# A change to a kernel

A Trainium2 kernel in Tile. Each change is traced through the code before it is run; then its result is given, and at the end why.

## The inputs

From the reference program:

~~~python
D_MODEL = 1024
BATCH = 1
SEQ = 1024
DEPTH = 2
D_MIX = 2 * D_MODEL
W_POOL = D_MIX // 4
W_FFT = D_MIX // 4
W_SSD = D_MIX // 4
W_ATTN = D_MIX - W_POOL - W_FFT - W_SSD
POOL_WINDOWS = (2, 4, 8, 16)
POOL_GC = W_POOL // len(POOL_WINDOWS)
SSD_HEAD_DIM = 64
SSD_HEADS = W_SSD // SSD_HEAD_DIM
SSD_GROUPS = 2
SSD_STATE = 128
CONV_K = 4
CONV_LEFT = 2
CONV_CH = W_SSD + 2 * SSD_GROUPS * SSD_STATE
CHUNK = 128
HEAD_DIM = 64
N_Q_HEADS = W_ATTN // HEAD_DIM
N_KV_HEADS = 2
Q_PER_KV = N_Q_HEADS // N_KV_HEADS
KV_W = N_KV_HEADS * HEAD_DIM
ROPE_AXIS_DIM = HEAD_DIM // 2
ROPE_THETA = 10000.0
GRID_W = 64
BLOCK_Q = CHUNK
N_META = 16
META_PAD = (-N_META) % CHUNK
NORM_EPS = 1e-6
SPLIT_SIZES = (W_POOL, W_POOL, W_FFT, W_FFT, CONV_CH, W_SSD, 2 * SSD_HEADS, W_ATTN, KV_W, KV_W, W_ATTN)
IN_COLS = sum(SPLIT_SIZES)
kernel_name = "hybrid_pool_fourier_ssd_gqa_encoder"
_drawn_inputs = setup_inputs
def setup_inputs(seed: int = 0) -> dict:
    key = jax.random.key(seed)
    ks = jax.random.split(key, 16)
    f32 = jnp.float32
    nrm = lambda k, shape, s: jax.random.normal(k, shape, f32) * s
    x = nrm(ks[0], (BATCH, SEQ, D_MODEL), 1.0)
    meta_tokens = nrm(ks[1], (N_META, D_MODEL), 1.0)
    norm_w = 1.0 + nrm(ks[2], (DEPTH, D_MODEL), 0.02)
    w_in = nrm(ks[3], (DEPTH, D_MODEL, IN_COLS), D_MODEL ** -0.5)
    w_out = nrm(ks[4], (DEPTH, D_MIX, D_MODEL), D_MIX ** -0.5)
    pool_w = nrm(ks[5], (DEPTH, len(POOL_WINDOWS), POOL_GC, POOL_GC), POOL_GC ** -0.5)
    pool_scale = 1.0 + nrm(ks[6], (DEPTH, W_POOL), 0.02)
    fourier_w = nrm(ks[7], (DEPTH, W_FFT, W_FFT), W_FFT ** -0.5)
    conv_w = nrm(ks[8], (DEPTH, CONV_K, CONV_CH), CONV_K ** -0.5)
    conv_b = nrm(ks[9], (DEPTH, CONV_CH), 0.02)
    dt0 = jnp.exp(jax.random.uniform(ks[10], (DEPTH, 2, SSD_HEADS), f32, np.log(1e-3), np.log(1e-1)))
    dt_bias = dt0 + jnp.log(-jnp.expm1(-dt0))
    a_log = jnp.log(jax.random.uniform(ks[11], (DEPTH, 2, SSD_HEADS), f32, 1.0, 16.0))
    d_skip = 1.0 + nrm(ks[12], (DEPTH, SSD_HEADS), 0.1)
    ssd_norm_w = 1.0 + nrm(ks[13], (DEPTH, W_SSD), 0.02)
    q_norm_w = 1.0 + nrm(ks[14], (DEPTH, HEAD_DIM), 0.02)
    k_norm_w = 1.0 + nrm(ks[15], (DEPTH, HEAD_DIM), 0.02)
    return {"x": x, "meta_tokens": meta_tokens, "norm_w": norm_w, "w_in": w_in, "w_out": w_out,
            "pool_w": pool_w, "pool_scale": pool_scale, "fourier_w": fourier_w,
            "conv_w": conv_w, "conv_b": conv_b, "dt_bias": dt_bias, "a_log": a_log,
            "d_skip": d_skip, "ssd_norm_w": ssd_norm_w, "q_norm_w": q_norm_w, "k_norm_w": k_norm_w}
def setup_inputs(seed=0):
    import zlib
    import numpy as np
    out = dict(_drawn_inputs(seed))
    spreads = {}
    factors = {'pool_scale': 8.0, 'conv_b': 2.744, 'ssd_norm_w': 4.53, 'q_norm_w': 8.0, 'k_norm_w': 8.0}
    for name, (base, spread) in spreads.items():
        noise = np.random.default_rng([zlib.crc32(name.encode()), seed]).standard_normal(out[name].shape)
        drawn = base * np.exp(spread * noise) if base else spread * noise
        out[name] = __import__('jax').numpy.asarray(drawn.astype(out[name].dtype))
    for name, factor in factors.items():
        out[name] = (out[name] * factor).astype(out[name].dtype)
    return out
~~~

## The kernel

This version passes the check below. Parts that the changes do not touch are left out, as marked.

~~~python
from contextlib import ExitStack
from inspect import isgenerator
from itertools import islice
import numpy as np
import concourse.bass as bass
import concourse.tile as tile
from concourse import mybir
from concourse._compat import with_exitstack
F32 = mybir.dt.float32
F32R = mybir.dt.float32r
AF = mybir.ActivationFunctionType
ALU = mybir.AluOpType
AX = mybir.AxisListType
PSUM = bass.MemoryType.PSUM
DRAM = bass.MemoryType.DRAM
D = 1024
SEQ = 1024
NM = 16
L = NM + SEQ
DEPTH = 2
EPS = 1e-6
CH = [(0, 348), (348, 346), (694, 346)]
SLOT = 1056
QC = 104
NQ = L // QC
KN = 116
KTS = [(k, min(KN, L - k)) for k in range(0, L, KN)]
HALF = L // 2
FT = [(0, 36), (36, 164), (164, 266), (265, 393), (393, 521)]
WINDOWS = (2, 4, 8, 16)
T_UP, T_GP, T_FA, T_FB, T_GF, T_XBC, T_Z, T_Q, T_K, T_V, T_GA = 0, 4, 8, 10, 12, 16, 24, 28, 32, 33, 34
NT = 38
V_NW, V_PS, V_CW, V_CB, V_SN, V_DS, V_QN, V_KN, V_DTB, V_AL = 0, 8, 12, 44, 52, 56, 60, 61, 62, 63
NV = 64
C_ID, C_BLK, C_MF, C_MB, C_RC, C_RC_END = 0, 128, 256, 360, 464, 464 + 96
NC = C_RC_END
@with_exitstack
def hybrid_trunk(ctx: ExitStack, tc: tile.TileContext, io, out, depth=DEPTH):
    nc = tc.nc
    const = ctx.enter_context(tc.tile_pool(name="const", bufs=1))
    bigp = ctx.enter_context(tc.tile_pool(name="bigp", bufs=1))
    wp = ctx.enter_context(tc.tile_pool(name="wp", bufs=2))
    smp = ctx.enter_context(tc.tile_pool(name="smp", bufs=2))
    psp = ctx.enter_context(tc.tile_pool(name="psp", bufs=2, space=PSUM))
    drp = ctx.enter_context(tc.tile_pool(name="drp", bufs=1, space=DRAM))
    ct = const.tile([128, NC], F32, name="ct")
    nc.sync.dma_start(ct, io["consts"])
    vecs = const.tile([128, DEPTH * NV], F32, name="vecs")
    nc.sync.dma_start(vecs, io["vecs"])
    ident = ct[:, C_ID:C_ID + 128]
    blk = ct[:, C_BLK:C_BLK + 128]
    ones = const.tile([128, 128], F32, name="ones")
    nc.vector.memset(ones, 1.0)
    epst = const.tile([128, 1], F32, name="epst")
    nc.vector.memset(epst, EPS)
    FW, TW = 17, 20
    NBIG, NBB = 30, 5
    WB = (4, 5)
    PB, KB, NPF, NACC = 2, 3, 14, 4
    SPARE = (('xx', 'xx', 'mm'), ('sc', 'sc', 'mm'), ('xx', 'mm', 'xx'), ('xx', 'sc', 'xx'))
    GK = 2
    FB = (5, 5, 4, 1, 4, 1, 6, 9)
    GA = (22, 23, 22, 13)
    PS, WF = 60, 1.5
    FK, GP = 3, 24
    FN = (9, 17, 17, 16, 27)
    PC = 8 // GK
    TP = 0
    FO = 'UPFDCCCCCRCCCZ'
    GF = 0
    LS = 38
    OS = (7, 8)
    PN, PG = ((8, 2, 8), (2, 2, 8)), ((0, 2, 4, 6), (0, 3, 6), (1, 3, 5))
    uid = [0]
    def nm(s):
        uid[0] += 1
        return f"{s}{uid[0]}"
    def big(dt=F32):
        return bigp.tile([128, SLOT], dt, name=nm("big"), tag="big", bufs=NBIG)
    SMB = {"n": 6, "s": 4}
    def sm(tag="n", dt=F32):
        pool = phase["p"] if tag == "q" else smp
        return pool.tile([128, 348], dt, name=nm("sm" + tag), tag="sm" + tag, bufs=phase["q"] if tag == "q" else SMB[tag])
    phase = {}
    def chunk_tile(tag, dt=F32):
        return phase["p"].tile([128, 348], dt, name=nm(tag), tag=tag, bufs=NPF if tag == "pf" else PB)
    def bb():
        return phase["p"].tile([128, 8 * QC], F32, name=nm("bb"), tag="bb", bufs=NBB)
    PSB = {"mm": 2, "sc": 1, "pv": 1, "xx": 1}
    turn = dict.fromkeys(PSB, 0)
    def ps(tag):
        ring = [tag] * PSB[tag] + [x for x, t in zip(("y0", "y1", "y2"), phase["spare"]) if t == tag]
        turn[tag] = (turn[tag] + 1) % len(ring)
        x = ring[turn[tag]]
        return psp.tile([128, 512], F32, name=nm("ps" + x), tag=x, bufs=PSB.get(x, 1))
    def f(ap):
        return ap.bitcast(F32)
    def split(hi, lo, src):
        nc.scalar.copy(hi, src)
        nc.vector.tensor_tensor(lo, src, f(hi), op=ALU.subtract)
    def mm3(out_ps, ah, al, bh, bl, start, stop):
        nc.tensor.matmul(out_ps, ah, bh, start=start, stop=False)
        nc.tensor.matmul(out_ps, ah, bl, start=False, stop=False)
        nc.tensor.matmul(out_ps, al, bh, start=False, stop=stop)
    def rstd(ssum, cw, n, tag="n"):
        lt = sm(tag)
        nc.scalar.activation(lt[:, :cw], ssum, AF.Ln, bias=epst, scale=1.0 / n)
        y = sm(tag)
        nc.scalar.activation(y[:, :cw], lt[:, :cw], AF.Exp, scale=-0.5)
        u = sm(tag)
        nc.scalar.activation(u[:, :cw], y[:, :cw], AF.Square)
        nc.vector.scalar_tensor_tensor(u[:, :cw], ssum, n * EPS, u[:, :cw], op0=ALU.add, op1=ALU.mult)
        nc.vector.tensor_scalar(u[:, :cw], u[:, :cw], -0.5 / n, 1.5, op0=ALU.mult, op1=ALU.add)
        nc.vector.tensor_tensor(y[:, :cw], y[:, :cw], u[:, :cw], op=ALU.mult)
        return y
# ... lines 116 to 118 left out
    s0.raws = {}
    def vec(l, col, n=1):
        return vecs[:, l * NV + col:l * NV + col + n]
    def load_h(s, src, ci):
        c0, cw = CH[ci]
        for d in range(8):
            nc.sync.dma_start(s.h[d][:, c0:c0 + cw], src(d, ci))
    def prenorm(l, s, ci):
        if ci == 0:
            s.hh = [big(F32R) for _ in range(8)]
            s.hl = [big(F32R) for _ in range(8)]
        c0, cw = CH[ci]
        ss = ps("xx")
        n = PN[l][ci]
        for i in range(n):
            eng = (nc.gpsimd, nc.vector)[i % 2]
            for d in range(i, 8, n):
                sq = sm()
                nc.scalar.activation(sq[:, :cw], s.h[d][:, c0:c0 + cw], AF.Square)
                if d == i:
                    acc = sq
                else:
                    eng.tensor_tensor(acc[:, :cw], acc[:, :cw], sq[:, :cw], op=ALU.add)
            nc.tensor.matmul(ss[:, :cw], ones, acc[:, :cw], start=(i == 0), stop=(i == n - 1))
        yield
        rs = rstd(ss[:, :cw], cw, D)
        yield
        for d in range(8):
            t = sm()
            hi, lo = s.hh[d][:, c0:c0 + cw], s.hl[d][:, c0:c0 + cw]
            nc.vector.scalar_tensor_tensor(t[:, :cw], s.h[d][:, c0:c0 + cw], vec(l, V_NW + d), rs[:, :cw], op0=ALU.mult, op1=ALU.mult)
            nc.scalar.copy(hi, t[:, :cw])
            (nc.gpsimd if d in PG[ci] else nc.vector).tensor_tensor(lo, t[:, :cw], f(hi), op=ALU.subtract)
            if d % 2:
                yield
    def wsplit(raws, cols=128):
        r = []
        for raw in raws:
            wh = wp.tile([128, 4, 128], F32R, name=nm("wh"), tag="wh", bufs=WB[1])
            wl = wp.tile([128, 4, 128], F32R, name=nm("wl"), tag="wl", bufs=WB[1])
            split(wh[:, :, :cols], wl[:, :, :cols], raw)
            r += [(wh[:, k, :cols], wl[:, k, :cols]) for k in range(4)]
        return r
    def wraw(src, cols=128):
        w = wp.tile([128, 4, 128], F32, name=nm("wr"), tag="wr", bufs=WB[0])
        nc.sync.dma_start(w[:, :, :cols], src)
        return w[:, :, :cols]
    def proj(s, w, evac, cols=128, ch=CH):
        for ci, (c0, cw) in enumerate(ch):
            p = ps("mm")
            for k in range(8):
                mm3(p[:cols, :cw], *w[k], s.hh[k][:, c0:c0 + cw], s.hl[k][:, c0:c0 + cw], k == 0, k == 7)
                if k % GK == GK - 1 and k < 7:
                    yield
            late = evac(ci, c0, cw, p[:cols, :cw])
            late = late if isgenerator(late) else iter(())
            next(late, None)
            yield
            yield from late
    def win_raw(l, t):
        return [wraw(io["w1"][l, t, :, 4 * i:4 * i + 4]) for i in range(2)]
    def win(l, t):
        return wsplit(s0.raws.pop((l, t), None) or win_raw(l, t))
    def proj_copy(s, w, ch=CH):
        t = big()
        yield from proj(s, w, lambda ci, c0, cw, p: nc.scalar.copy(t[:, c0:c0 + cw], p), ch=ch)
        return t
    def keep_raw(s, key, i, w, n, cols=128, ch=CH):
        if key not in s.gd:
            s.gd[key] = drp.tile([n, cols, L], F32, name=nm("gd"))
        def evac(ci, c0, cw, p):
            t = sm("s")
            nc.scalar.copy(t[:cols, :cw], p)
            nc.sync.dma_start(s.gd[key][i, :, c0:c0 + cw], t[:cols, :cw])
        yield from proj(s, w, evac, cols, ch)
    def spill(l, s, t0, n, key, ch=CH):
        for i in range(n):
            yield from keep_raw(s, key, i, win(l, t0 + i), n, ch=ch)
    def spill_dt(l, s):
        s.gd["dt"] = drp.tile([1, 40, L], F32, name=nm("gd"))
        w = []
        for k in (0, 4):
            raw = wraw(io["wdt"][l, :, k:k + 4], 64)
            t = wp.tile([128, 4, 128], F32R, name=nm("wh"), tag="wh", bufs=WB[1])
            split(t[:, :, 0:64], t[:, :, 64:128], raw)
            w += [t[:, i] for i in range(4)]
        for c0, cw in CH:
            p = ps("mm")
            for k in range(8):
                for i, x in enumerate((s.hh, s.hl)):
                    nc.tensor.matmul(p[:, :cw], w[k], x[k][:, c0:c0 + cw], start=(k + i == 0), stop=(k + i == 8))
                if k % GK == GK - 1:
                    yield
            t = sm("s")
            nc.scalar.copy(t[0:40, :cw], p[64:104, :cw])
            nc.vector.tensor_tensor(t[0:40, :cw], t[0:40, :cw], p[0:40, :cw], op=ALU.add)
            nc.sync.dma_start(s.gd["dt"][0, :, c0:c0 + cw], t[:40, :cw])
    def fft_proj(l, s):
        for i in range(2):
            c = 1 - i
            for kind in range(2):
                ws = []
                for k in (0, 4):
                    a = wraw(io["w1"][l, T_FA + i, :, k:k + 4])
                    b = wraw(io["w1"][l, T_FB + i, :, k:k + 4])
                    r = (a, b)[kind]
                    nc.vector.tensor_tensor(r[:, :, c:], a[:, :, c:], b[:, :, c:], op=(ALU.add, ALU.subtract)[kind])
                    ws += wsplit([r])
                u = yield from proj_copy(s, ws)
                def fold(o, u, op):
                    nc.vector.tensor_tensor(o[:, 1:HALF], u[:, 1:HALF], u[:, HALF + 1:L][:, ::-1], op=op)
                def fold2(dst, v):
                    w = big()[0:v.shape[0], 0:HALF + 1]
                    for o, n0, n1, op in ((0, 0, 32, ALU.add), (32, 0, 4, ALU.subtract), (36, 32, 260, ALU.add), (265, 4, 260, ALU.subtract)):
                        nc.vector.tensor_tensor(w[:, o:o + n1 - n0], v[:, n0:n1], v[:, HALF + 1 - n1:HALF + 1 - n0][:, ::-1], op=op)
                    nc.scalar.copy(w[:, 264:265], v[:, HALF // 2:HALF // 2 + 1])
                    nc.sync.dma_start(dst, w)
                if i == 0 and kind == 1:
                    y = big()[0:1, 0:HALF + 1]
                    nc.vector.tensor_copy(y, u[0:1, 0:HALF + 1])
                    fold(y, u[0:1], ALU.add)
                    fold2(s.md["ny"], y)
                if kind == 1:
                    nc.vector.memset(u[:, 0:HALF + 1:HALF], 0.0)
                fold(u, u, (ALU.add, ALU.subtract)[kind])
                fold2(s.md["r"][2 * i + kind], u[:, 0:HALF + 1])
                yield
    def silu_(aps):
        for ap in aps:
            nc.scalar.activation(ap, ap, AF.Silu)
        tc.keep_in_program_order(nc.scalar.preload_act_table_set("natural_log_exp_and_others"))
    def gates(s, src, n0, n):
        g = [big() for _ in range(n)]
        for i in range(n):
            nc.sync.dma_start(g[i][:, s.out], src[n0 + i, :, s.out])
        silu_([t[:, s.out] for t in g])
        return g
    def whole(m):
        return lambda s, i, k, ci: m[i][k][:, s.ch[ci][0]:sum(s.ch[ci])]
    def load_mixed(s, key):
        m = [[big(F32R) for _ in range(4)] for _ in range(2)]
        for c0, cw in s.ch:
            for k in range(4):
                t = sm("s")
                nc.sync.dma_start(t[:, :cw], s.md[key][k, :, c0:c0 + cw])
                split(m[0][k][:, c0:c0 + cw], m[1][k][:, c0:c0 + cw], t[:, :cw])
        return whole(m)
    def outproj(l, s, g, mixed, src, dst, chunks=(0, 1, 2), pool=False, sink=None):
        part = mixed()
        for d in range(8):
            w = wsplit([wraw(io["w2"][l, g, d])])
            for ci in chunks:
                c0, cw = s.ch[ci]
                ht = sm("s")[:, :cw]
                nc.sync.dma_start(ht, src(d, ci)[:, -cw:])
                p = ps("mm")
                for k in range(4):
                    mm3(p[:, :cw], *w[k], part(s, 0, k, ci), part(s, 1, k, ci), k == 0, k == 3)
                o = ht
                if sink is not None:
                    if len(sink) == d:
                        sink.append(big())
                    o = sink[d][:, c0:c0 + cw]
                if pool:
                    t = sm("s")[:, :cw]
                    nc.scalar.copy(t, p[:, :cw])
                    nc.gpsimd.tensor_tensor(o, ht, t, op=ALU.add)
                else:
                    nc.vector.tensor_tensor(o, ht, p[:, :cw], op=ALU.add)
                nc.sync.dma_start(dst(d, ci)[:, -cw:], o)
                yield
    def pool_group(l, s, g):
# ... lines 291 to 293 left out
        nc.vector.memset(u[:, 8 + L:16 + L], 0.0)
        nc.sync.dma_start(u[:, 8:8 + L], s.gd["u"][g])
        yield
        if g % 2 == 0:
# ... lines 298 to 321 left out
        for c0, cw in s.ch:
# ... lines 323 to 327 left out
            p = ps("xx")
# ... lines 329 to 354 left out
            p = ps("xx")[0:n]
# ... lines 356 to 366 left out
        def load(src, rows, n):
            t, r = big(), big(F32R)
            nc.sync.dma_start(t[rows, :n], src)
            split(r[rows, 0:n], r[rows, 528:528 + n], t[rows, :n])
            return r[rows, 0:n], r[rows, 528:528 + n]
        every, one = slice(0, 128), slice(0, 1)
        fe, fo, m1, m2 = [], [], s.mt[:2], s.mt[2:]
# ... lines 374 to 378 left out
        ny, mn = r, r[0:65, 528:1040]
# ... lines 380 to 389 left out
        for n0, n1 in FT:
# ... lines 391 to 393 left out
                p = ps("xx")
# ... lines 395 to 416 left out
        def table(i):
            if i < 4:
                tabs[i] = big(F32R)
                nc.gpsimd.dma_start(tabs[i][:, :1048].rearrange("p (n k) -> p n k", n=2), io["dl"][i % 2, (i // 2 + i) % 2])
# ... lines 421 to 430 left out
                    p = ps("xx")[:, :kw]
# ... lines 432 to 447 left out
    def fft_mix(l, s):
        g = s.gf
        fm = [], []
        s.fm = whole(fm)
        for d in range(4):
            y, hi, lo = s.fy[d][:, s.out], big(F32R), big(F32R)
            nc.vector.tensor_tensor(y, y, g[d][:, s.out], op=ALU.mult)
            split(hi[:, s.out], lo[:, s.out], y)
            fm[0].append(hi)
            fm[1].append(lo)
            yield
# ... lines 459 to 464 left out
        ss = ps("xx")
        nc.tensor.matmul(ss[:, :cw], blk, sq[:, :cw], start=True, stop=True)
        rs = rstd(ss[:, :cw], cw, 64, "q")
# ... lines 468 to 479 left out
    def att_kv(l, s):
# ... lines 481 to 484 left out
        s.vt = phase["p"].tile([128, len(KTS), 2, 64], F32, name=nm("vt"), tag="vt", bufs=1)
        def evac(ci, c0, cw, p):
            r = yield from qk_chunk(l, s, V_KN, c0, cw, p)
            cs = slice(c0, c0 + cw)
            for v in range(2):
                src = r[64 * v:64 * v + 64, :cw]
                nc.scalar.copy(s.k1[v][0:64, cs], src)
                nc.scalar.copy(s.k1[v][64:128, cs], src)
                nc.vector.tensor_tensor(s.k3[v][0:64, cs], src, f(s.k1[v])[64 * v:64 * v + 64, cs], op=ALU.subtract)
# ... lines 494 to 500 left out
            p = ps("xx")
# ... lines 502 to 507 left out
    def att_q(l, s, t):
        s1 = [big(F32R) for _ in range(2)]
        def evac(ci, c0, cw, p):
            r = yield from qk_chunk(l, s, V_QN, c0, cw, p)
            cs = slice(c0, c0 + cw)
            for e in range(2):
                src = r[64 * e:64 * e + 64, :cw]
                hi = s1[e][64 * e:64 * e + 64, cs]
                nc.scalar.copy(hi, src)
                nc.vector.tensor_tensor(s1[e][64 - 64 * e:128 - 64 * e, cs], src, f(hi), op=ALU.subtract)
        yield from proj(s, win(l, T_Q + t), evac, ch=s.ch)
        s.s1[t] = s1
        yield
    def att_max(l, s, t):
        s1, k1 = s.s1[t], s.k1[t // 2]
        o = s.ch[0][0]
        qn = KN if o == 0 else 128
        q0s = [min(q, L - qn) for q in range(o, L, qn)]
        mx = phase["p"].tile([128, 9, 2, 3], F32, name=nm("mx"), tag="mx", bufs=1)
        s.q2[t] = [big(F32R) for _ in range(2)]
        for e in range(2):
            nc.gpsimd.dma_start(s.q2[t][e][0:64, s.out], s1[e][64 * e:64 * e + 64, s.out])
        for e in range(2):
            for q, q0 in enumerate(q0s):
                for ci, (c0, cw) in enumerate(CH):
                    p = ps("sc")
                    nc.tensor.matmul(p[:qn, :cw], s1[e][:, q0:q0 + qn], k1[:, c0:c0 + cw], start=True, stop=True)
                    nc.vector.tensor_reduce(mx[:qn, q, e, ci:ci + 1], p[:qn, :cw], axis=AX.X, op=ALU.max)
                yield
        mneg = phase["p"].tile([128, 9, 33], F32, name=nm("mneg"), tag="mneg", bufs=1)
        nc.gpsimd.memset(mneg, 0.0)
        for e in range(2):
            nc.vector.tensor_reduce(mneg[:qn, 0:len(q0s), 32 * e], mx[:qn, 0:len(q0s), e], axis=AX.X, op=ALU.max, negate=True)
        for i in range(0, len(q0s), 4):
            p = ps("xx")
            qs = q0s[i:i + 4]
            for j in range(len(qs)):
                nc.tensor.transpose(p[:33, j * qn:j * qn + qn], mneg[:qn, i + j, :], ident[:qn, :qn])
            for e in range(2):
                nc.scalar.copy(s.q2[t][e][64:65, qs[0]:qs[0] + len(qs) * qn], p[32 * e:32 * e + 1, :len(qs) * qn])
        yield
    def att_main(l, s, t):
# ... lines 550 to 553 left out
        def score(c0, cw, k):
# ... lines 555 to 558 left out
                p = ps("sc")
                nc.tensor.matmul(p[:n, :cw], k1[:, k0:k0 + n], s1[e][:, cs], start=True, stop=False)
                nc.tensor.matmul(p[:n, :cw], k3[0:65, k0:k0 + n], q2[e][0:65, cs], start=False, stop=True)
                pf = chunk_tile("pf")
                nc.scalar.activation(pf[:n, :cw], p[:n, :cw], AF.Exp, scale=0.125)
                pfs.append(pf)
            for e, pf in enumerate(pfs):
# ... lines 566 to 568 left out
                elif k == 1:
                    accs[c0, e] = phase["p"].tile([128, 348], F32, name=nm("acc"), tag="acc", bufs=NACC)
# ... lines 571 to 574 left out
        def weigh(batch):
            for (c0, cw, k), pfs in batch:
                n = KTS[k][1]
                if k == 0:
                    hold["pv"] = ps("pv")
                for e in range(2):
                    nc.tensor.matmul(hold["pv"][64 * e:64 * e + 64, :cw], s.vt[:n, k, v, :], pfs[e][:n, :cw], start=(k == 0), stop=(k == len(KTS) - 1))
                if k == len(KTS) - 1:
                    nc.scalar.copy(o[:, c0:c0 + cw], hold["pv"][:, :cw])
        def divide(c0, cw):
            cs = slice(c0, c0 + cw)
            sums = ps("xx")
            for x in range(2):
                nc.tensor.matmul(sums[64 * x:64 * x + 64, :cw], ones[:KN, :64], accs[c0, x][:KN, :cw], start=True, stop=True)
            ri, rn = sm(), sm()
            nc.scalar.activation(ri[:, :cw], sums[:, :cw], AF.Ln)
            nc.scalar.activation(ri[:, :cw], ri[:, :cw], AF.Exp, scale=-1.0)
            nc.vector.tensor_tensor(rn[:, :cw], ri[:, :cw], sums[:, :cw], op=ALU.mult)
            nc.vector.scalar_tensor_tensor(ri[:, :cw], rn[:, :cw], 2.0, ri[:, :cw], op0=ALU.subtract, op1=ALU.mult)
            nc.vector.scalar_tensor_tensor(o[:, cs], ri[:, :cw], -1.0, o[:, cs], op0=ALU.mult, op1=ALU.mult)
        first, hold, last = {}, {}, []
        n, nb = 0, len(KTS) // KB
        for c0, cw in s.ch:
            for b in range(nb):
                batch = []
                for k in range(b * KB, b * KB + KB):
                    if n == GA[t]:
                        g = yield from proj_copy(s, win(l, T_GA + t), s.ch)
                    n += 1
                    batch.append(((c0, cw, k), score(c0, cw, k)))
                    yield
                weigh(last)
                if b == 1 and (c0, cw) != s.ch[0]:
                    divide(*before)
                last = batch
# ... lines 610 to 616 left out
        nc.vector.tensor_tensor(o[:, s.out], o[:, s.out], g[:, s.out], op=ALU.mult)
        nc.sync.dma_start(s.md["a"][t, :, s.out], o[:, s.out])
        yield
    def ssd_dt(l, s):
        s.csd = drp.tile([NQ, 2, 8, QC], F32, name=nm("csd"))
        s.ecd = drp.tile([NQ, 2, 8, QC], F32, name=nm("ecd"))
        s.ded = drp.tile([2, 8, NQ], F32, name=nm("ded"))
        s.tkd = drp.tile([NQ, QC, 144], F32, name=nm("tkd"))
        R = slice(0, 40)
        a = wp.tile([40, 1], F32, name=nm("a"), tag="a", bufs=1)
        nc.scalar.activation(a, vec(l, V_AL)[R], AF.Exp)
        nc.vector.tensor_scalar(a, a, -1.0, None, op0=ALU.mult)
        for q0 in range(0, NQ, 2):
            n = 2
            w = n * QC
            v = big()
            x, e, u, dt, t1 = [v[:, i * w:i * w + w] for i in range(5)]
            nc.sync.dma_start(x[R], s.gd["dt"][0, :, q0 * QC:q0 * QC + w])
            nc.vector.tensor_scalar(x[R], x[R], vec(l, V_DTB)[R], None, op0=ALU.add)
            nc.scalar.activation(e[R], x[R], AF.Abs)
            nc.scalar.activation(e[R], e[R], AF.Exp, scale=-1.0)
            nc.vector.tensor_scalar(u[R], e[R], 1.0, None, op0=ALU.add)
            nc.vector.scalar_tensor_tensor(e[R], u[R], 1.0, e[R], op0=ALU.subtract, op1=ALU.subtract)
            nc.scalar.activation(u[R], u[R], AF.Ln)
            nc.vector.tensor_tensor(u[R], u[R], e[R], op=ALU.subtract)
            nc.vector.scalar_tensor_tensor(dt[R], x[R], 0.0, u[R], op0=ALU.max, op1=ALU.add)
            nc.vector.tensor_scalar(x[R], dt[R], a, None, op0=ALU.mult)
            nc.vector.memset(t1[32:64], 0.0)
            for i in range(n):
                c = slice(i * QC, (i + 1) * QC)
                nc.vector.tensor_tensor_scan(t1[0:32, c], ones[0:32, :QC], x[0:32, c], 0.0, op0=ALU.mult, op1=ALU.add)
                nc.vector.tensor_tensor_scan(t1[32:40, c][:, ::-1], ones[32:40, :QC], x[32:40, c][:, ::-1], 0.0, op0=ALU.mult, op1=ALU.add)
            by_q = lambda ap: ap.rearrange("p (q t) -> p q t", t=QC)
            cs = by_q(t1[R])
            ce = wp.tile([40, 4], F32, name=nm("ce"), tag="ce", bufs=2)[:, :n]
            nc.vector.tensor_copy(ce[0:32], cs[0:32, :, QC - 1])
            nc.vector.tensor_copy(ce[32:40], cs[32:40, :, 0])
            nc.vector.tensor_tensor(by_q(e[R]), ce.unsqueeze(2).broadcast_to([40, n, QC]), cs, op=ALU.subtract)
            nc.scalar.activation(e[R], e[R], AF.Exp)
            nc.vector.tensor_tensor(t1[64:104], e[R], dt[R], op=ALU.mult)
            nc.scalar.activation(u[R], t1[R], AF.Exp)
            nc.scalar.activation(ce, ce, AF.Exp)
            for i, r in ((0, slice(0, 8)), (1, slice(32, 40))):
                nc.sync.dma_start(s.csd[q0:q0 + n, i].rearrange("q r t -> r q t"), by_q(t1[r]))
                nc.sync.dma_start(s.ecd[q0:q0 + n, i].rearrange("q r t -> r q t"), by_q(u[r]))
                nc.sync.dma_start(s.ded[i, :, q0:q0 + n], ce[r])
            nc.vector.tensor_scalar(t1[R], t1[R], -1.0, None, op0=ALU.mult)
            p = ps("xx")
            for i in range(n):
                c = slice(i * QC, (i + 1) * QC)
                nc.tensor.transpose(p[:QC, 144 * i:144 * i + 104], t1[:104, c], ident[:104, :104])
                nc.tensor.transpose(p[:QC, 144 * i + 104:144 * i + 144], dt[:40, c], ident[:40, :40])
            t = sm("s")
            nc.scalar.copy(t[:QC, :144 * n], p[:QC, :144 * n])
            nc.sync.dma_start(s.tkd[q0:q0 + n].rearrange("q t c -> t q c"), t[:QC, :144 * n].rearrange("t (q c) -> t q c", c=144))
            yield
    def ssd_conv(l, s, t):
        x = big()
        nc.vector.memset(x[:, 0:2], 0.0)
        nc.vector.memset(x[:, 2 + L:4 + L], 0.0)
        yield from proj(s, win(l, T_XBC + t), lambda ci, c0, cw, p: nc.scalar.copy(x[:, 2 + c0:2 + c0 + cw], p))
        y = big()
        nc.scalar.activation(y[:, :L], x[:, 0:L], AF.Identity, bias=vec(l, V_CB + t), scale=vec(l, V_CW + t))
        for j in range(1, 4):
            nc.vector.scalar_tensor_tensor(y[:, :L], x[:, j:j + L], vec(l, V_CW + 8 * j + t), y[:, :L], op0=ALU.mult, op1=ALU.add)
        nc.sync.dma_start(s.md["x"][t], y[:, :L])
        yield
    def ssd_tok(s, q):
        qs = slice(q * QC, (q + 1) * QC)
        px = ps("sc")
        for j in range(4):
            nc.tensor.transpose(px[:QC, j * 128:j * 128 + 128], s.xbc[j][:, qs], ident)
        pb = ps("xx")
        for g in range(2):
            nc.tensor.transpose(pb[:QC, g * 128:g * 128 + 128], s.xbc[4 + g][:, qs], ident)
        bt = sm("q")[:QC, :256]
        nc.scalar.copy(bt, pb[:QC, :256])
        return px, bt
    def hv(ap):
        return ap.rearrange("p (j a c) -> p j a c", a=2, c=64)
    def ssd_state(s, i, q, x, bt, st, xw, new, tag="pv"):
        w = s.tok[q][:, 64 + 32 * i:72 + 32 * i].rearrange("p (a j) -> p j a", j=4)
        nc.vector.tensor_tensor(hv(xw), hv(x[:QC]), w.unsqueeze(3).broadcast_to([QC, 4, 2, 64]), op=ALU.mult)
# ... lines 700 to 709 left out
    def ssd_off(s, q, st, tag):
        qs = slice(q * QC, (q + 1) * QC)
        p = ps(tag)
        for j in range(4):
            nc.tensor.matmul(p[:, j * QC:(j + 1) * QC], st[:, j * 128:j * 128 + 128], s.xbc[6 + j // 2][:, qs], start=True, stop=True)
        return p[:, :4 * QC]
    def ssd_load(l, s):
        s.decb = phase["p"].tile([128, 2, 8, NQ], F32, name=nm("decb"), tag="decb", bufs=1)
        nc.sync.dma_start(s.decb, s.ded.rearrange("a r q -> (a r q)").partition_broadcast(128))
        s.tok = []
        s.gap = phase["p"].tile([QC, NQ, 8], F32, name=nm("gap"), tag="gap", bufs=1)
        for q0 in (0, 5):
# ... lines 722 to 730 left out
    def ssd_bwd(l, s):
        s.sb = {}
        st = None
        for q in range(NQ - 1, 0, -1):
            px, bt = ssd_tok(s, q)
            xw = big()[:QC, :512]
            if q % 2:
                t = big()
            st = ssd_state(s, 1, q, px, bt, st, xw, t[:, 512 * (q % 2):512 * (q % 2) + 512], ("pv", "xx")[q % 2])
            s.sb[q - 1] = st
            yield
    def ssd_fwd(l, s):
# ... lines 743 to 746 left out
        def prepare(q):
# ... lines 748 to 756 left out
            pc = ps("xx")
            for g in range(2):
                nc.tensor.matmul(pc[:QC, g * QC:(g + 1) * QC], s.xbc[4 + g][:, qs], s.xbc[6 + g][:, qs], start=True, stop=True)
            cfb = phase["p"].tile([128, 4 * QC], F32, name=nm("cfb"), tag="cfb", bufs=1)[:QC].rearrange("p (g t) -> p g t", t=QC)
# ... lines 761 to 792 left out
            pd = ps("xx")
# ... lines 794 to 820 left out
    def ssd_fin(l, s, ci):
        c0, cw = s.ch[ci]
        cs = slice(c0, c0 + cw)
        z = phase["p"].tile([128, 4, 348], F32, name=nm("z"), tag="z", bufs=1)
# ... lines 825 to 835 left out
        ss = ps("xx")
        nc.tensor.matmul(ss[:, :cw], ones, acc[:, :cw], start=True, stop=True)
        rs = rstd(ss[:, :cw], cw, 512)
# ... lines 839 to 841 left out
    def ssd_parts(s, chunks):
        m, t = {}, None
        for ci in chunks:
            c0, cw = s.ch[ci]
            for j in range(4):
                for i in range(2):
                    n = len(m) % 3
                    if n == 0:
                        t = big(F32R)
                    m[i, j, ci] = t[:, 352 * n:352 * n + cw]
                split(m[0, j, ci], m[1, j, ci], s.y[j][:, c0:c0 + cw])
        return lambda s, i, k, ci: m[i, k, ci]
    def run(*gens):
        for g in gens:
            for _ in g:
                pass
    def weave(*streams):
        st = [[iter(g), n, 0] for g, n in streams]
        while st:
            x = min(st, key=lambda x: (x[2] + 0.5) / x[1])
            x[2] += 1
            if next(x[0], StopIteration) is StopIteration:
                st.remove(x)
            else:
                yield
    def chain(*gens):
        for g in gens:
            yield from g
    nc.scalar.preload_act_table_set("natural_log_exp_and_others")
    def hidden():
        t = [drp.tile([8, 128, cw], F32, name=nm("hd")) for _, cw in CH]
        return lambda d, ci: t[ci][d]
    def by_rows(x, off=0):
        return lambda d, ci: x[d * 128:d * 128 + 128, max(CH[ci][0] - off, 0):sum(CH[ci]) - off]
    def layer(l):
        s = S()
        s.ch = [(NM, CH[0][1] - NM)] + CH[1:] if l == depth - 1 else CH
        s.out = slice(s.ch[0][0], L)
        s.md, s.s1, s.q2, s.xbc, s.z, s.gd, s.h = {}, {}, {}, {}, [], {}, []
        return s
    hsrc = by_rows(io["xT"])
    s = layer(0)
    s.h = [big() for _ in range(8)]
    phase["spare"] = SPARE[0]
    load_h(s, hsrc, 0)
    for t in (T_K, T_V):
        s0.raws[0, t] = win_raw(0, t)
    for ci in (1, 2):
        load_h(s, hsrc, ci)
    for l in range(depth):
        last = l == depth - 1
        scope = ExitStack()
        phase["p"], phase["q"] = scope.enter_context(tc.tile_pool(name=nm("attp"), bufs=1)), 4
        phase["spare"] = SPARE[0]
        conv = iter([ssd_conv(l, s, t) for t in range(8)])
        parts = {"U": spill(l, s, T_UP, 4, "u"), "P": spill(l, s, T_GP, 4, "p", s.ch), "D": chain(spill_dt(l, s), ssd_dt(l, s)), "F": spill(l, s, T_GF, 4, "f", s.ch),
                 "Z": spill(l, s, T_Z, 4, "z", s.ch), "R": fft_proj(l, s)}
        fill = chain(*[parts[x] if x in parts else next(conv) for x in FO])
        for g, shape in (("a", [4, 128, L]), ("p", [4, 128, L]), ("r", [4, 128, HALF + 1]), ("ny", [1, HALF + 1])):
            s.md[g] = drp.tile(shape, F32, name=nm("md"))
        s.md["x"] = drp.tile([8, 128, L], F32, name=nm("md"))
        kv = att_kv(l, s)
        if l == 0:
            run(prenorm(l, s, 0), weave((islice(kv, 2 * PC + 2), 2 * PC + 2), (prenorm(l, s, 1), 6)), weave((islice(kv, 2 * PC + 2), 2 * PC + 2), (prenorm(l, s, 2), 6)))
        else:
            run(weave((islice(kv, 4 * PC + 4), 4 * PC + 4), (prenorm(l, s, 2), 6)))
        s.h = None
        run(weave((kv, 2 * PC + 4), (islice(fill, FK * PC), FK * PC)))
        phase["spare"] = SPARE[1]
        run(weave((chain(att_q(l, s, 0), att_max(l, s, 0)), 3 * PC + 6 + 18), (islice(fill, FN[0] * PC), FN[0] * PC)))
        for t in range(4):
            if t < 3:
                side = [att_q(l, s, t + 1), att_max(l, s, t + 1)]
            else:
                side = [pool_group(l, s, g) for g in range(4)]
            n = FN[t + 1] * PC
            if t < 3:
                run(weave((att_main(l, s, t), LS + 3 * PC), (chain(*side), 20 + 3 * PC + 6), (islice(fill, n), n)))
        d0, d1, d2 = [hidden() for _ in range(3)]
        def early():
            s.pm = load_mixed(s, "p")
            for _ in range(GP):
                yield
        fill2 = chain(early(), outproj(l, s, 0, lambda: s.pm, hsrc, d0), outproj(l, s, 1, lambda: s.fm, d0, d2), outproj(l, s, 3, lambda: s.am, d2, d1, pool=True))
        main = att_main(l, s, 3)
        run(weave((islice(main, LS + 3 * PC - 1), LS + 3 * PC - 1), (chain(*side), PS), (chain(fill, islice(fill2, GP + FB[0])), WF * (n + GP + FB[0]))))
        def stage(gen, steps, n):
            run(weave((gen, steps), (islice(fill2, n), n)))
        phase["spare"] = SPARE[2]
        tabs = fft_tables(l, s)
        next(tabs)
        run(islice(fill2, 1))
        run(weave((tabs, 5), (main, 2.5), (islice(fill2, FB[2] - 1), FB[2] - 1)))
        scope.close()
        phase["p"], phase["q"] = scope.enter_context(tc.tile_pool(name=nm("ssdp"), bufs=1)), 3
        stage(fft_inner(l, s), 9, FB[1])
        outer = fft_outer(l, s)
        stage(islice(outer, OS[0]), OS[0], FB[3])
        s.gf = gates(s, s.gd["f"], 0, 4)
        stage(islice(outer, OS[1]), OS[1], FB[4])
        run(ssd_load(l, s))
        stage(outer, 16 - sum(OS), FB[5])
        run(fft_mix(l, s), islice(fill2, 24 - sum(FB[:6])))
        phase["spare"] = SPARE[3]
        bwd = ssd_bwd(l, s)
        stage(islice(bwd, 4), 4, FB[6])
        s.am = load_mixed(s, "a")
        stage(bwd, 5, FB[7])
        hsrc = by_rows(out, NM) if last else hidden()
        sink = None if last else []
        tail = lambda chunks: outproj(l, s, 2, lambda: ssd_parts(s, chunks), d1, hsrc, chunks, sink=sink)
        fwd = ssd_fwd(l, s)
        n = 48 - FB[6] - FB[7]
        stage(islice(fwd, FW), FW, n)
        run(weave((fwd, 22 - FW), (tail((0, 1)), TW)))
        scope.close()
        rest = tail((2,))
        if last:
# ... lines 960 to 965 left out
def _rnd12(x):
    b = np.ascontiguousarray(x, np.float32).view(np.uint32).astype(np.uint64)
    b = (b + 0x7FF + ((b >> 12) & 1)) & 0xFFFFF000
    return b.astype(np.uint32).view(np.float32)
def _constants():
# ... lines 971 to 983 left out
    sc = 1.0 / np.sqrt(float(L) * 512.0)
    m = np.arange(257)
    ang = 2 * np.pi / 512 * ((m[:, None] * m[None, :]) % 512)
    cm, sn = np.cos(ang) * sc, np.sin(ang) * sc
    cc = np.concatenate([cm[:128, 0::2], cm[:128, 1::2], sn[:128, 0:256:2], sn[:128, 1::2]], 1).astype(f32)
    cn = np.stack([np.r_[cm[128, 0::2], sn[128, 1::2]], np.r_[cm[128, 0::2], -sn[128, 1::2]]]).astype(f32)
    dl = np.zeros((2, 2, 128, 2, 524), f32)
    dw = np.zeros((96, 4, 262), f32)
    for kind, fn in ((0, np.cos), (1, np.sin)):
        for diff in range(2):
            n = np.arange(HALF // 2 + 1 - diff)
            k = np.arange((kind + diff) % 2, HALF + 1, 2)
            tab = fn(2 * np.pi / L * ((n[:, None] * k[None, :]) % L))
            hi = _rnd12(tab)
            lo = _rnd12(tab - hi)
            first = (32, 4)[diff]
            for j, (r0, r1) in enumerate(((first, first + 128), (first + 128, len(n)))):
                for o, part in ((0, hi), (262, lo)):
                    dl[kind, diff, :r1 - r0, j, o:o + len(k)] = part[r0:r1]
            for r0, part in ((0, hi), (32, hi), (64, lo)):
                dw[r0:r0 + first, 2 * kind + diff, :len(k)] = part[:first]
    rows = np.repeat(np.arange(16, dtype=f32), 64)
    cols = np.tile(np.arange(64, dtype=f32), 16)
# ... lines 1007 to 1013 left out
    cosT = np.ascontiguousarray(np.tile(cosT, (2, 1)), f32)
    sinT = np.ascontiguousarray(np.tile(sinT, (2, 1)), f32)
    return {"consts": c, "cc": cc, "cn": cn, "dl": dl, "dw": dw, "cosT": cosT, "sinT": sinT}
def _layout(i):
    a = {k: np.asarray(v) for k, v in i.items()}
    w_in = a["w_in"]
    o_up, o_gp, o_uf, o_gf, o_x, o_z, o_dt, o_q, o_k, o_v, o_ga = 0, 512, 1024, 1536, 2048, 3072, 3584, 3600, 4112, 4240, 4368
    starts = [o_up + 128 * t for t in range(4)] + [o_gp + 128 * t for t in range(4)]
    cols = [np.arange(s0, s0 + 128) for s0 in starts]
    cols += [o_uf + np.arange(0, 256, 2), o_uf + np.arange(1, 256, 2)]
    cols += [o_uf + np.r_[256, np.arange(510, 256, -2)], o_uf + np.arange(511, 256, -2)]
    starts = [o_gf + 128 * t for t in range(4)] + [o_x + 128 * t for t in range(8)] + [o_z + 128 * t for t in range(4)]
    starts += [o_q + 128 * t for t in range(4)] + [o_k, o_v] + [o_ga + 128 * t for t in range(4)]
    cols += [np.arange(s0, s0 + 128) for s0 in starts]
    cols = np.concatenate(cols)
    w1 = w_in[:, :, cols].reshape(DEPTH, 8, 128, NT, 128).transpose(0, 3, 2, 1, 4)
    perm = np.array([0, 2, 4, 6, 1, 3, 5, 7])
    r40 = np.concatenate([perm] * 4 + [8 + perm])
    wdt = np.zeros((DEPTH, 1024, 64), np.float32)
    wdt[:, :, :40] = w_in[:, :, o_dt + r40]
    wdt = wdt.reshape(DEPTH, 8, 128, 64).transpose(0, 2, 1, 3)
    w2 = a["w_out"].reshape(DEPTH, 4, 4, 128, 8, 128).transpose(0, 1, 4, 3, 2, 5)
    fw = a["fourier_w"]
    rows = np.concatenate([np.arange(128), [128], np.arange(511, 384, -1), np.arange(256, 128, -1), [384], np.arange(257, 384)])
    fwn = fw[:, [128, 384]]
    fw = fw[:, rows].reshape(DEPTH, 4, 128, 512)
    fw[:, 1::2, 0] = 0
    r128 = np.resize(r40, 128)
    v = []
    for l in range(DEPTH):
        col = lambda x: x.reshape(-1, 128).T
        v += [col(a["norm_w"][l]), col(a["pool_scale"][l]), col(a["conv_w"][l].reshape(-1)), col(a["conv_b"][l]),
              col(a["ssd_norm_w"][l]), col(np.repeat(a["d_skip"][l], 64)), col(np.tile(a["q_norm_w"][l], 2)), col(np.tile(a["k_norm_w"][l], 2)),
              a["dt_bias"][l].reshape(-1)[r128][:, None], a["a_log"][l].reshape(-1)[r128][:, None]]
    xT = np.concatenate([a["meta_tokens"], a["x"][0]], 0).T
    r = {"xT": xT, "w1": w1, "wdt": wdt, "w2": w2, "fw": fw, "fwn": fwn, "pool_w": a["pool_w"], "vecs": np.concatenate(v, 1)}
    r.update(_constants())
    return {k: np.ascontiguousarray(x) for k, x in r.items()}
def kernel(**inputs):
    import concourse.bacc as _bacc
    from concourse.bass_utils import run_bass_kernel_spmd as _run
    arrays = _layout(inputs)
    nc = _bacc.Bacc("TRN2", target_bir_lowering=False, num_devices=1)
    io = {k: nc.dram_tensor(k, v.shape, mybir.dt.from_np(v.dtype), kind="ExternalInput").ap() for k, v in arrays.items()}
    out = nc.dram_tensor("out", (D, SEQ), F32, kind="ExternalOutput").ap()
    with tile.TileContext(nc) as tc:
        hybrid_trunk(tc, io, out)
    r = _run(nc, [arrays], core_ids=[0])
    return np.ascontiguousarray(r.results[0]["out"].T)[None]
~~~

## The check

Each version is built for the chip and then run in the instruction-level simulator with its race detector on. The run must end, and the outputs must be finite and agree with the reference within bounds. A version can fail by a data race, a semaphore race, a deadlock, NaN or inf, wrong values, a read of memory that it has not written, or a refusal by the build. The simulator fills memory that was never written with NaN and refuses most reads of bytes that still belong to an earlier tile. Tile gives a tile its slot at its first write; tiles of one tag take their slots in the order in which the code first writes them, while other ready work may be reordered; a deadlock over slots is found when the kernel is built.

## Change 1, to the kernel above

~~~diff
--- before.py
+++ after.py
@@ -56,17 +56,17 @@
     FW, TW = 17, 20
     NBIG, NBB = 30, 5
     WB = (4, 5)
-    PB, KB, NPF, NACC = 2, 3, 14, 4
+    KB, NPF, NACC = 3, 14, 4
     SPARE = (('xx', 'xx', 'mm'), ('sc', 'sc', 'mm'), ('xx', 'mm', 'xx'), ('xx', 'sc', 'xx'))
     GK = 2
     FB = (5, 5, 4, 1, 4, 1, 6, 9)
     GA = (22, 23, 22, 13)
-    PS, WF = 60, 1.5
-    FK, GP = 3, 24
-    FN = (9, 17, 17, 16, 27)
+    PS, WF = 68, 1.5
+    GP = 24
+    FN = (12, 14, 14, 15, 22)
     PC = 8 // GK
     TP = 0
-    FO = 'UPFDCCCCCRCCCZ'
+    FO = 'UPFDCCCCCCCCZ'
     GF = 0
     LS = 38
     OS = (7, 8)
@@ -83,7 +83,7 @@
         return pool.tile([128, 348], dt, name=nm("sm" + tag), tag="sm" + tag, bufs=phase["q"] if tag == "q" else SMB[tag])
     phase = {}
     def chunk_tile(tag, dt=F32):
-        return phase["p"].tile([128, 348], dt, name=nm(tag), tag=tag, bufs=NPF if tag == "pf" else PB)
+        return phase["x"].tile([128, 348], dt, name=nm(tag), tag=tag, bufs=NPF)
     def bb():
         return phase["p"].tile([128, 8 * QC], F32, name=nm("bb"), tag="bb", bufs=NBB)
     PSB = {"mm": 2, "sc": 1, "pv": 1, "xx": 1}
@@ -144,11 +144,11 @@
         rs = rstd(ss[:, :cw], cw, D)
         yield
         for d in range(8):
-            t = sm()
+            t = s.h[d][:, c0:c0 + cw]
             hi, lo = s.hh[d][:, c0:c0 + cw], s.hl[d][:, c0:c0 + cw]
-            nc.vector.scalar_tensor_tensor(t[:, :cw], s.h[d][:, c0:c0 + cw], vec(l, V_NW + d), rs[:, :cw], op0=ALU.mult, op1=ALU.mult)
-            nc.scalar.copy(hi, t[:, :cw])
-            (nc.gpsimd if d in PG[ci] else nc.vector).tensor_tensor(lo, t[:, :cw], f(hi), op=ALU.subtract)
+            nc.vector.scalar_tensor_tensor(t, t, vec(l, V_NW + d), rs[:, :cw], op0=ALU.mult, op1=ALU.mult)
+            nc.scalar.copy(hi, t)
+            (nc.gpsimd if d in PG[ci] else nc.vector).tensor_tensor(lo, t, f(hi), op=ALU.subtract)
             if d % 2:
                 yield
     def wsplit(raws, cols=128):
@@ -195,7 +195,7 @@
         for i in range(n):
             yield from keep_raw(s, key, i, win(l, t0 + i), n, ch=ch)
     def spill_dt(l, s):
-        s.gd["dt"] = drp.tile([1, 40, L], F32, name=nm("gd"))
+        s.gd["dt"] = drp.tile([1, 41, L], F32, name=nm("gd"))
         w = []
         for k in (0, 4):
             raw = wraw(io["wdt"][l, :, k:k + 4], 64)
@@ -210,39 +210,58 @@
                 if k % GK == GK - 1:
                     yield
             t = sm("s")
-            nc.scalar.copy(t[0:40, :cw], p[64:104, :cw])
-            nc.vector.tensor_tensor(t[0:40, :cw], t[0:40, :cw], p[0:40, :cw], op=ALU.add)
-            nc.sync.dma_start(s.gd["dt"][0, :, c0:c0 + cw], t[:40, :cw])
-    def fft_proj(l, s):
-        for i in range(2):
-            c = 1 - i
-            for kind in range(2):
-                ws = []
-                for k in (0, 4):
-                    a = wraw(io["w1"][l, T_FA + i, :, k:k + 4])
-                    b = wraw(io["w1"][l, T_FB + i, :, k:k + 4])
-                    r = (a, b)[kind]
-                    nc.vector.tensor_tensor(r[:, :, c:], a[:, :, c:], b[:, :, c:], op=(ALU.add, ALU.subtract)[kind])
-                    ws += wsplit([r])
-                u = yield from proj_copy(s, ws)
-                def fold(o, u, op):
-                    nc.vector.tensor_tensor(o[:, 1:HALF], u[:, 1:HALF], u[:, HALF + 1:L][:, ::-1], op=op)
-                def fold2(dst, v):
-                    w = big()[0:v.shape[0], 0:HALF + 1]
-                    for o, n0, n1, op in ((0, 0, 32, ALU.add), (32, 0, 4, ALU.subtract), (36, 32, 260, ALU.add), (265, 4, 260, ALU.subtract)):
-                        nc.vector.tensor_tensor(w[:, o:o + n1 - n0], v[:, n0:n1], v[:, HALF + 1 - n1:HALF + 1 - n0][:, ::-1], op=op)
-                    nc.scalar.copy(w[:, 264:265], v[:, HALF // 2:HALF // 2 + 1])
-                    nc.sync.dma_start(dst, w)
-                if i == 0 and kind == 1:
-                    y = big()[0:1, 0:HALF + 1]
-                    nc.vector.tensor_copy(y, u[0:1, 0:HALF + 1])
-                    fold(y, u[0:1], ALU.add)
-                    fold2(s.md["ny"], y)
-                if kind == 1:
-                    nc.vector.memset(u[:, 0:HALF + 1:HALF], 0.0)
-                fold(u, u, (ALU.add, ALU.subtract)[kind])
-                fold2(s.md["r"][2 * i + kind], u[:, 0:HALF + 1])
+            nc.scalar.copy(t[0:41, :cw], p[64:105, :cw])
+            nc.vector.tensor_tensor(t[0:41, :cw], t[0:41, :cw], p[0:41, :cw], op=ALU.add)
+            nc.sync.dma_start(s.gd["dt"][0, :, c0:c0 + cw], t[:41, :cw])
+    def fold(o, u, op, eng=None):
+        (eng or nc.vector).tensor_tensor(o[:, 1:HALF], u[:, 1:HALF], u[:, HALF + 1:L][:, ::-1], op=op)
+    def fold2(dst, v, w):
+        for o, n0, n1, op in ((0, 0, 32, ALU.add), (32, 0, 4, ALU.subtract), (36, 32, 260, ALU.add), (265, 4, 260, ALU.subtract)):
+            nc.vector.tensor_tensor(w[:, o:o + n1 - n0], v[:, n0:n1], v[:, HALF + 1 - n1:HALF + 1 - n0][:, ::-1], op=op)
+        nc.scalar.copy(w[:, 264:265], v[:, HALF // 2:HALF // 2 + 1])
+        nc.sync.dma_start(dst, w)
+    def fft_proj(l, s, pool):
+        half = [(0, HALF // 2 + 2), (HALF // 2 + 2, HALF // 2)]
+        def tmp(tag, n, dt=F32, bufs=2):
+            return pool.tile([128, n], dt, name=nm(tag), tag=tag, bufs=bufs)
+        for kind in range(2):
+            op = (ALU.add, ALU.subtract)[kind]
+            p = [[ps(x) for x in ("sc", "pv")], [ps("xx"), ps("xx")]]
+            for d in range(8):
+                if d % 4 == 0:
+                    ws = []
+                    for i in range(2):
+                        c = 1 - i
+                        a = wraw(io["w1"][l, T_FA + i, :, d:d + 4])
+                        b = wraw(io["w1"][l, T_FB + i, :, d:d + 4])
+                        r = (a, b)[kind]
+                        nc.vector.tensor_tensor(r[:, :, c:], a[:, :, c:], b[:, :, c:], op=op)
+                        ws.append(wsplit([r]))
+                t, o, r = s.h[d], tmp("fo", HALF + 2), tmp("fr", 2 * HALF + 4, F32R)
+                if kind == 0:
+                    nc.scalar.copy(o[:, 0:HALF + 1:HALF], t[:, 0:HALF + 1:HALF])
+                else:
+                    nc.gpsimd.memset(o[:, 0:HALF + 1:HALF], 0.0)
+                fold(o, t, op, (nc.vector, nc.gpsimd)[d % 2])
+                nc.gpsimd.memset(o[:, HALF + 1:HALF + 2], 0.0)
+                hi, lo = r[:, 0:HALF + 2], r[:, HALF + 2:]
+                split(hi, lo, o)
+                for i in range(2):
+                    for q, (c0, cw) in zip(p[i], half):
+                        mm3(q[:, :cw], *ws[i][d % 4], hi[:, c0:c0 + cw], lo[:, c0:c0 + cw], d == 0, d == 7)
                 yield
+            for i in range(2):
+                u = tmp("fu", HALF + 2)
+                for q, (c0, cw) in zip(p[i], half):
+                    nc.scalar.copy(u[:, c0:c0 + cw], q[:, :cw])
+                fold2(s.md["r"][2 * i + kind], u[:, 0:HALF + 1], tmp("fw", HALF + 1))
+            yield
+    def fft_middle(s):
+        u = big()[0:1]
+        nc.sync.dma_start(u[:, :L], s.gd["dt"][0, 40:41])
+        fold(u, u, ALU.add)
+        fold2(s.md["ny"], u[:, 0:HALF + 1], big()[0:1, 0:HALF + 1])
+        yield
     def silu_(aps):
         for ap in aps:
             nc.scalar.activation(ap, ap, AF.Silu)
@@ -631,7 +650,7 @@
             w = n * QC
             v = big()
             x, e, u, dt, t1 = [v[:, i * w:i * w + w] for i in range(5)]
-            nc.sync.dma_start(x[R], s.gd["dt"][0, :, q0 * QC:q0 * QC + w])
+            nc.sync.dma_start(x[R], s.gd["dt"][0, R, q0 * QC:q0 * QC + w])
             nc.vector.tensor_scalar(x[R], x[R], vec(l, V_DTB)[R], None, op0=ALU.add)
             nc.scalar.activation(e[R], x[R], AF.Abs)
             nc.scalar.activation(e[R], e[R], AF.Exp, scale=-1.0)
@@ -894,8 +913,8 @@
         phase["p"], phase["q"] = scope.enter_context(tc.tile_pool(name=nm("attp"), bufs=1)), 4
         phase["spare"] = SPARE[0]
         conv = iter([ssd_conv(l, s, t) for t in range(8)])
-        parts = {"U": spill(l, s, T_UP, 4, "u"), "P": spill(l, s, T_GP, 4, "p", s.ch), "D": chain(spill_dt(l, s), ssd_dt(l, s)), "F": spill(l, s, T_GF, 4, "f", s.ch),
-                 "Z": spill(l, s, T_Z, 4, "z", s.ch), "R": fft_proj(l, s)}
+        parts = {"U": spill(l, s, T_UP, 4, "u"), "P": spill(l, s, T_GP, 4, "p", s.ch), "D": chain(spill_dt(l, s), ssd_dt(l, s), fft_middle(s)), "F": spill(l, s, T_GF, 4, "f", s.ch),
+                 "Z": spill(l, s, T_Z, 4, "z", s.ch)}
         fill = chain(*[parts[x] if x in parts else next(conv) for x in FO])
         for g, shape in (("a", [4, 128, L]), ("p", [4, 128, L]), ("r", [4, 128, HALF + 1]), ("ny", [1, HALF + 1])):
             s.md[g] = drp.tile(shape, F32, name=nm("md"))
@@ -905,8 +924,10 @@
             run(prenorm(l, s, 0), weave((islice(kv, 2 * PC + 2), 2 * PC + 2), (prenorm(l, s, 1), 6)), weave((islice(kv, 2 * PC + 2), 2 * PC + 2), (prenorm(l, s, 2), 6)))
         else:
             run(weave((islice(kv, 4 * PC + 4), 4 * PC + 4), (prenorm(l, s, 2), 6)))
+        with tc.tile_pool(name=nm("foldp"), bufs=1) as foldp:
+            run(weave((kv, 2 * PC + 4), (fft_proj(l, s, foldp), 18)))
         s.h = None
-        run(weave((kv, 2 * PC + 4), (islice(fill, FK * PC), FK * PC)))
+        phase["x"] = scope.enter_context(tc.tile_pool(name=nm("expp"), bufs=1))
         phase["spare"] = SPARE[1]
         run(weave((chain(att_q(l, s, 0), att_max(l, s, 0)), 3 * PC + 6 + 18), (islice(fill, FN[0] * PC), FN[0] * PC)))
         for t in range(4):
@@ -1031,6 +1052,7 @@
     r40 = np.concatenate([perm] * 4 + [8 + perm])
     wdt = np.zeros((DEPTH, 1024, 64), np.float32)
     wdt[:, :, :40] = w_in[:, :, o_dt + r40]
+    wdt[:, :, 40] = w_in[:, :, o_uf + 256]
     wdt = wdt.reshape(DEPTH, 8, 128, 64).transpose(0, 2, 1, 3)
     w2 = a["w_out"].reshape(DEPTH, 4, 4, 128, 8, 128).transpose(0, 1, 4, 3, 2, 5)
     fw = a["fourier_w"]
~~~

### Trace

1. Hunks, in order.
- Constants: `PB` and `FK` go; `PS` 60→68, `FN` and `FO` change, "R" leaves `FO`.
- `chunk_tile`: pool `phase["x"]`, always `NPF` buffers.
- `prenorm`: the normalised value goes in place into `s.h[d]`, no `sm()` tile.
- `spill_dt`: 41 rows, PSUM rows 64:105 and 0:41.
- `fft_proj`: folds `s.h` first, then projects; tags fo, fr, fu, fw; banks sc, pv, xx, xx. `fft_middle` is new.
- `ssd_dt` loads rows `R`.
- Main: `fft_middle` joins "D"; pools `foldp` and `expp`; `s.h = None` moves later.
- `_layout`: `wdt` column 40 is channel `o_uf + 256`.

2. `PB`, `chunk_tile`. The printed caller is `chunk_tile("pf")` in `score`, after `phase["x"]` is set; 14 buffers as before. `main` also resumes before `scope.close()`. A caller inside `qk_chunk` or an SSD function would lie in left-out lines and is not guessed at.

3. `prenorm`. `t` is `s.h[d][:, c0:c0+cw]`, and the output and first input have identical patterns. Do the squares read h before the overwrite? `rs` derives from `ss`, which needs every square of that chunk. Does anyone still need raw h? The residual comes from `src(d, ci)`: `io["xT"]` in layer 0, the `hidden()` DRAM tiles later. In layer 1 the sink tile is also read by the store `dma_start(dst(d, ci)...)`; that read precedes the overwrite in program order, and the tile tracker orders the two. Chunk 2 of the sink is disjoint from chunks 0 and 1. Closed.

4. `spill_dt`. Weights hold hi in columns 0:64 and lo in 64:128, so column 40 lands on PSUM rows 40 and 104. `p[64:105]` covers 104 and starts at 64; `t[0:41]` starts at 0. The stop condition `k + i == 8` holds only at k=7, i=1. The DRAM tile has 41 rows, all written by `t[:41]`. `ssd_dt` selects 40 rows for the 40-partition destination. Closed.

5. The middle channel. The old source was row 0 of i=0, kind=1, where `c = 1` leaves b's column 0 alone; T_FB's first column is `o_uf + 256`. The new `wdt[:, :, 40]` is the same column, within its 64. `fft_middle` loads 1040 values, folds 1:520 against 521:1040 reversed, and leaves 0 and 520 alone, as the old `y` did. `fold2` writes w at 0:32, 32:36, 36:264, 264 and 265:521, hence all 521 columns. `s.md["ny"]` exists before `fill` first runs, since generators are lazy.

6. `fft_proj` arithmetic. Projection is linear, so fold-then-project equals project-then-fold. Kind 0 keeps columns 0 and 520; kind 1 zeroes them, matching the old `memset`. The destination index `2 * i + kind` is unchanged. Columns of `o`: 0 and 520 (copy or memset), 1:520 (fold), 521 (memset), so all 522 are written before `split`. `r` is 1044 wide, hi 0:522, lo 522:1044. `half` is (0,262),(262,260), sum 522, each at most 512 fp32. `ws[i][d % 4]` indexes four tuples, and `ws` is rebuilt at d=4.

7. Engines. The odd-d fold and the memsets on `nc.gpsimd` touch only SBUF; the Trainium skill's PSUM page bars that engine from PSUM alone. The PSUM reads are `nc.scalar.copy(u..., q...)`, on ScalarE. Closed.

8. Banks. With SPARE[0] the xx ring is xx, y0, y1; mm is mm, mm, y2; sc and pv have one each. `fft_proj` holds sc, pv and two of the xx ring for eight d steps. The four groups sit in four banks, so no start flag clears another group's bits. Can `kv` deadlock against them? Its `ps("xx")` calls can land on a held bank and wait. What releases it is the d=7 matmuls and the `u` copies, which need `wh`/`wl`, `wr` and foldp slots but no kv result through xx.

9. `wh` slots, five. If K and V both keep two, the first fft tile takes the fifth, and the second waits for K's chunk 2 matmuls. Those need an mm bank, freed by earlier evacuation, and `hh`/`hl`, already written. Then d=4's two tiles take K's other slot and the slot freed after d=3. No edge returns to a bank that fft holds. `wr`: four raws per half, each released by the add or the split. Closed, with the left-out `att_kv` lines unseen.

10. `big` slots. h stays 8 tiles longer: 8 + 16 (`hh`, `hl`) + 4 (k1, k3) = 28 of 30, plus any kv temporary. Layer 0 already had h chunk 2 live beside them while kv ran. `fft_proj` takes no `big`. Later tiles (`s1` in `att_q`) merely wait for h, whose last readers are the folds. `fft_middle` takes two, as a conv does, and releases them without needing a later tile.

11. Space in bytes per partition, rows padded to 32. bigp 30×4224 = 126720; wp 14×2048 + 32 + 2×32 = 28768; smp 10×1408 = 14080; const 2240+512+512+32 = 3296: 172864. attp printed: smq 5632, vt 4608, mx 224, mneg 1216, acc 5632 = 17312. foldp: fo 4224, fr 2×4192 = 8384, fu 4224, fw 4224 = 21056. Total 211232 against about 212,800, about 1,600 left. expp is 19712, so foldp needs 1344 more than the old pf. Left-out attp or wp tiles over about 1,600 bytes would break it; none is printed. Pool order is stack-like: foldp closes before expp opens.

12. Step counts. Does `load_mixed(s, "p")` still follow all pool groups in program order? Old fill: U, P, F, Z 48 each = 192, D 12+5, convs 8×13 = 104, R 4×13 = 52: 365. Consumed before t=3: (3+9+17+17+16)×4 = 248, leaving 117. `early` starts at key 117.5/205.5 = 0.572, by which side had 34 calls of weight 60. New: 192+18+104 = 314, consumed (12+14+14+15)×4 = 220, leaving 94; key 94.5/175.5 = 0.538, by which weight 68 allows side 37 calls. What finished in 34 calls finishes in 37. `gd["u"]` and `gd["p"]` are complete after 96 steps, well before t=3. `fill` is still exhausted there, so `gd["dt"]`, `md["x"]` and `md["ny"]` exist before SSD and FFT use.

13. `md["r"]` is written before attention, and the table stages start after. pf's first write reuses foldp bytes; foldp's work depends on nothing in attention, so that wait ends.

14. Weighing. No fault appears in the printed lines. The riskiest new access is the pair of xx banks held across yields while `kv` asks for the same ring; it closes because the d=4 and d=7 work needs no kv result through xx. The next risk is about 1,600 bytes of room with attp partly unseen, then an unseen `chunk_tile` caller. The forecast is that the version passes.

Verdict before the run: it passes the check (chance of passing: 77 in 100).

### Result

The version passed the check. It also gave the right result on a Trainium2 chip.

## Why change 1 passed

A near version produced NaN or inf:

~~~text
NonfiniteError: md15_125 has 44544 nan elements, 100%
~~~

From that version to this one:

~~~diff
--- before.py
+++ after.py
@@ -62,7 +62,7 @@
     FB = (5, 5, 4, 1, 4, 1, 6, 9)
     GA = (22, 23, 22, 13)
-    PS, WF = 60, 1.5
+    PS, WF = 68, 1.5
     GP = 24
-    FN = (12, 14, 14, 14, 23)
+    FN = (12, 14, 14, 15, 22)
     PC = 8 // GK
     TP = 0
~~~

The easiest break is trace order between two woven generators. `load_mixed(s, "p")` in `early()` reads `s.md["p"]`; the four `pool_group` generators produce it. Tile orders accesses as the code traces them, so a load traced first reads unwritten DRAM. That rule is from the code and Tile.

`weave` picks the smallest `(x[2] + 0.5) / x[1]`. After the change `fill` has 314 steps, 220 spent before t=3, so 94 remain. `early()` starts at 94.5/175.5 = 0.538, by which `PS` 68 allows the pool stream 37 calls. The kernel before the change gave it 34 and passed, so 34 suffice.

The near version has `PS` 60 and `FN = (12, 14, 14, 14, 23)`: 216 spent, 98 left, start at 98.5/181.5 = 0.543, only 33 calls. Counting `nm` calls, 8 for h, 4 for `wraw`, `attp` 13, makes "md15" layer 0's `s.md["p"]`. Its 44544 elements are 128 × 348, one chunk-0 load, 100% NaN. Likely the last group's slice; the store is in left-out `pool_group` lines. `PS` is the cure: the new `FN` with 60 would give 32 calls (not run).

The trace in hindsight. Step 12 decided it: 34 calls before, 37 allowed after, start keys 0.572 and 0.538; all recount correctly. Step 14 put the `xx` banks first, while the near run shows the pool order had the thinnest printed margin. The pass settles the doubts on the about 1,600 bytes, the `xx` ring and other `chunk_tile` callers. Steps 2, 9 and 11 rested partly on left-out lines; step 12 needed none for its count, because it compared against the 34 calls that sufficed.

To carry over. When a change alters how many steps a woven filler has left or the weights in `weave`, recompute how many producer calls precede the first load of a DRAM tile, and compare with a count known to suffice.
